# A change to a kernel

A Trainium2 kernel in Tile for eight cores. Each change is traced through the code before it is run; then its result is given, and at the end why.

## The inputs

From the reference program:

~~~python
D_MODEL = 1024
BATCH = 1
SEQ = 1024
DEPTH = 2
CHUNK = 64
N_A_LAYERS = DEPTH // 2
N_B_LAYERS = DEPTH - N_A_LAYERS
HEAD_DIM = 64
MEM_TOKENS = 256
MEM_HEADS = 4
MEM_WIDTH = MEM_HEADS * HEAD_DIM
MIX_WIDTH = D_MODEL
LRU_WIDTH = MIX_WIDTH - MEM_WIDTH
RG_BLOCKS = 8
RG_BLOCK_WIDTH = LRU_WIDTH // RG_BLOCKS
CONV_WIDTH = 4
RG_C = 8.0
SWA_HEADS = LRU_WIDTH // HEAD_DIM
SWA_KV_HEADS = 4
SWA_GROUP = SWA_HEADS // SWA_KV_HEADS
SWA_Q_WIDTH = SWA_HEADS * HEAD_DIM
SWA_KV_WIDTH = SWA_KV_HEADS * HEAD_DIM
WINDOW = 128
WINDOW_CHUNKS = WINDOW // CHUNK
BAND = WINDOW_CHUNKS * CHUNK
D_FF = 4 * D_MODEL
N_BUCKETS = 32
MAX_DISTANCE = 128
EPS = 1e-6
NEG_INF = -1e30
kernel_name = 'yoco_rglru_swa_sink_hybrid'
~~~

The reference program's inputs, by name, type and shape, before any split over the cores:

~~~text
x: bfloat16 [1, 1024, 1024]
mem: bfloat16 [1, 256, 1024]
mem_norm_g: bfloat16 [1024]
mix_norm_g: bfloat16 [2, 1024]
mlp_norm_g: bfloat16 [2, 1024]
w_mem_kv: bfloat16 [2, 1024, 512]
w_out: bfloat16 [2, 1024, 1024]
w1: bfloat16 [2, 1024, 4096]
w2: bfloat16 [2, 4096, 1024]
a_w_in: bfloat16 [1, 1024, 1792]
a_conv_w: bfloat16 [1, 4, 768]
a_conv_b: bfloat16 [1, 768]
a_gx_w: bfloat16 [1, 8, 96, 96]
a_gx_b: bfloat16 [1, 768]
a_ga_w: bfloat16 [1, 8, 96, 96]
a_ga_b: bfloat16 [1, 768]
a_lambda: bfloat16 [1, 768]
kv_norm_g: bfloat16 [1024]
w_kv_shared: bfloat16 [1024, 512]
b_w_in: bfloat16 [1, 1024, 1024]
b_sinks: bfloat16 [1, 12]
rel_bias: bfloat16 [32, 12]
final_norm_g: bfloat16 [1024]
~~~

## The kernel

This version passes the check below. Parts that the changes do not touch are left out, as marked.

~~~python
import numpy as np
from concourse import mybir, bass
from concourse.libnrt import PhysicalAddress, get_dma_mask_from_physical, logical_to_physical_core_id
from concourse.masks import make_identity
BF = mybir.dt.bfloat16
F16 = mybir.dt.float16
F32 = mybir.dt.float32
AF = mybir.ActivationFunctionType
ALU = mybir.AluOpType
AX = mybir.AxisListType
ENG = mybir.EngineType
D = 1024
EPS = 1e-6
FI = 256.0
# ... lines 15 to 33 left out
def _send(cc, arm, dst, src, sem, target):
# ... lines 35 to 37 left out
    cc.remote_dma(dst, src, remote_sem=sem, pid=pa.pnc, routing_id=pa.rid, dma_engine_mask=m)
def _inc(arm, a, b):
    return bin(_mask(arm, a, b)).count("1")
def kernel(tc, ins, outs):
    nc = tc.nc
    V, S, T, G, SP = nc.vector, nc.scalar, nc.tensor, nc.gpsimd, nc.sync
# ... lines 44 to 53 left out
    oh_d = nc.inline_tensor(oh, name="onehot")
    fd = nc.dram_tensor("fbias", [12, 192], BF)
    gath = nc.dram_tensor("gath", [8, 128, 1024], BF)
    with tc.sbuf_pool(name="c", bufs=1) as cp, tc.sbuf_pool(name="w", bufs=1) as wp, \
         tc.sbuf_pool(name="b", bufs=6) as bp, tc.sbuf_pool(name="m", bufs=1) as mp, \
         tc.psum_pool(name="ps", bufs=4) as pp, tc.psum_pool(name="acc", bufs=4) as ap_:
        def ps(shape, dt=F32):
            return pp.tile(shape, dt, name="ps", tag="ps")
        def acc(shape=(128, 4, 128)):
            return [ap_.tile(list(shape), F32, name="acc", tag="acc") for _ in range(2)]
        def big(shape, dt=F32, name="big"):
            return bp.tile(shape, dt, name=name, tag="big")
        ident = cp.tile([128, 128], F16, name="ident")
        identb = cp.tile([128, 128], BF, name="identb")
# ... lines 68 to 70 left out
        swp = cp.tile([128, 128], F16, name="swp")
        dumm = cp.tile([1, 8], F32, name="dumm")
        kvs = cp.tile([128, 256], F16, name="kvs")
        kvg = cp.tile([128, 8, 256], F16, name="kvg")
        pk = cp.tile([128, 12], F32, name="pk")
        pkg = cp.tile([128, 8, 12], F32, name="pkg")
        hown = cp.tile([128, 9, 128], F16, name="hown")
        hoth = cp.tile([128, 9, 128], F16, name="hoth")
        psend = cp.tile([128, 1024], F16, name="psend")
        precv = cp.tile([128, 1024], F16, name="precv")
        ksend = cp.tile([128, 2, 64], F16, name="ksend")
        kh = cp.tile([128, 2, 64], F16, name="kh")
        vown = cp.tile([128, 256], F16, name="vown")
        vb0 = cp.tile([128, 256], F16, name="vb0")
        xown = cp.tile([128, 1024], BF, name="xown", tag="xown")
        xhal = big([3, 1024], BF, name="xhal")
        mt = cp.tile([128, 16], F32, name="mt")
        gr16 = cp.tile([16, 128], BF, name="gr16")
        gr = cp.tile([32, 128], BF, name="gr")
        cw30 = cp.tile([30, 128], BF, name="cw30")
        xrT = cp.tile([128, 6, 131], F16, name="xrT", tag="xrT")
        xcT = cp.tile([128, 6, 128], F16, name="xcT")
        dg = cp.tile([128, 6, 4, 128], BF, name="dg", tag="dg")
        gw = cp.tile([128, 2, 3, 2, 384], BF, name="gw", tag="gw")
        brow = cp.tile([6, 3, 128], BF, name="brow")
        bsel = cp.tile([6, 6, 128], BF, name="bsel")
        onesf = cp.tile([128, 128], F32, name="onesf")
        dgr = mp.tile([128, 128], F32, name="dgr")
        dgh = mp.tile([3, 4], F32, name="dgh")
        st0 = mp.tile([128, 2], F32, name="st0")
        memt = big([128, 2, 1024], BF, name="memt")
        rb = cp.tile([32, 12], BF, name="rb")
        skb = cp.tile([128, 12], BF, name="skb")
        ohf = cp.tile([32, 192], F32, name="ohf")
        ohs = cp.tile([32, 192], BF, name="ohs")
        fsb = cp.tile([12, 192], BF, name="fsb")
        wm = wp.tile([128, 8, 128], BF, name="wm")
        win = wp.tile([128, 8, 1792], BF, name="win", tag="win")
        wo = wp.tile([128, 8, 1024], BF, name="wo", tag="wo")
        gT = cp.tile([128, 48], F32, name="gT")
        gmix0, gmix1, gmem, gmlp0, gmlp1, gkv = (gT[:, 8 * i:8 * i + 8] for i in range(6))
        cwT = cp.tile([128, 30], F32, name="cwT")
        AA = cp.tile([128, 6, 9], F32, name="AA")
        HH = cp.tile([128, 6, 9], F32, name="HH")
        zz = cp.tile([128, 128], F32, name="zz")
        cs = cp.tile([128, 6], F32, name="cs")
        sk8 = cp.tile([128, 12], F32, name="sk8")
        g1 = cp.tile([128, 16], F32, name="g1")
        aw = ins["a_w_in"][0].rearrange("(k p) c -> p k c", p=128)
        def table(func):
            S.activation(dumm[:, 4:5], dumm[:, 0:1], func)
        hist = []
        def sync_dep(inst, on, why):
            tc.add_manual_dep(inst.ins, on.ins.name, mybir.DependencyInfo(mybir.DependencyClass.Sync, mybir.DependencyReason.DATA), reason=why)
        def wdma(out, in_, depth=3, after=None):
            i = SP.dma_start(out=out, in_=in_)
            if len(hist) >= depth:
                sync_dep(i, hist[-depth], "bounded prefetch")
            if after is not None:
                sync_dep(i, after, "prefetch window")
            hist.append(i)
            return i
        def load_w1(l, qs, first=None):
            out = []
            for q in qs:
                t = wp.tile([128, 8, 512], BF, name="w1", tag=f"w1{q}")
                src = ins["w1"][l].rearrange("(k p) c -> p k c", p=128)
                for h in range(2):
                    wdma(t[:, :, h * 256:h * 256 + 256], src[:, :, q * 512 + h * 256:q * 512 + h * 256 + 256], after=first)
                    first = None
                out.append(t)
            return out
        def load_w2(l):
            out = []
            for q in range(4):
                t = wp.tile([128, 4, 1024], BF, name="w2", tag=f"w2{q}")
                for h in range(2):
                    r0_ = q * 512 + h * 256
                    wdma(t[:, 2 * h:2 * h + 2, :], ins["w2"][l, r0_:r0_ + 256, :].rearrange("(k p) c -> p k c", p=128))
                out.append(t)
            return out
# ... lines 152 to 156 left out
        def evac_g(dst, src, g, k0=0, n=8, dve=5):
# ... lines 158 to 168 left out
            r = mp.tile([128, w], F32, name="rb_", tag=tag)
# ... lines 170 to 172 left out
        with tc.manual_schedule(), tc.collective(
                replica_groups=[list(range(8))],
                shared_outs=[kvg[:], pkg[:], hoth[:], precv[:], kh[:], vb0[:], gath[1:8]], sems=14) as cc:
            s_kv, s_rg, s_h0, s_p0, s_hal, s_h1, s_p1, *s_o = cc.sems
            V.memset(gw[:].rearrange("p a b c d -> p (a b c d)").bitcast(F32), 0.0)
            S.dma_start(out=cw30[24:30, :], in_=ins["a_lambda"][0].rearrange("(n c) -> n c", c=128))
            S.dma_start(out=cw30[0:24, :], in_=ins["a_conv_w"][0].rearrange("w (n c) -> (w n) c", c=128))
            S.dma_start(out=gr16[:], in_=ins["mix_norm_g"].rearrange("l (k p) -> (l k) p", p=128))
            SP.dma_start(out=xown[:], in_=ins["x"][0, bass.ds(pid * 128, 128), :])
            pm = ((pid + 7) % 8)
            SP.dma_start(out=xhal[:], in_=ins["x"][0, bass.ds(pm * 128 + 125, 3), :])
# ... lines 184 to 218 stand in the diff
            t = ps([128, 16], BF)
            T.transpose(t[:], gr16[:], identb[0:16, 0:16])
            V.tensor_copy(gT[:, 0:16], t[:])
# ... lines 222 to 229 stand in the diff
            for k in range(8):
                T.transpose(th[:, k, 0:3], xhal[:, k * 128:(k + 1) * 128], identb[0:3, 0:3])
            S.activation(psend[:], xown[:], AF.Square, accum_out=st0[:, 0:1])
            V.scalar_tensor_tensor(precv[0:3, :], xhal[:], 1.0, xhal[:], ALU.mult, ALU.mult, accum_out=st0[0:3, 1:2])
            S.activation(st0[:, 0:1], st0[:, 0:1], AF.Sqrt, scale=1.0 / D, bias=EPS)
            S.activation(st0[0:3, 1:2], st0[0:3, 1:2], AF.Sqrt, scale=1.0 / D, bias=EPS)
            evac_g(hT0[:, :, 3:131], t, gmix0, 0, 8, 8)
            V.tensor_tensor(hT0[:, :, 0:3], th[:, :, 0:3], gmix0.unsqueeze(2).to_broadcast([128, 8, 3]), ALU.mult)
# ... lines 238 to 244 left out
            def xr_bank(b0):
                t = ps([128, 3, 131])
                for i in range(3):
                    c = 768 + (b0 + i) * 128
                    for k in range(8):
                        T.matmul(t[:, i, :], lhsT=win[:, k, c:c + 128], rhs=hT0[:, k, :], start=(k == 0), stop=(k == 7))
                return t
            t0_ = xr_bank(0)
            tr = ps([128, 132])
            T.matmul(tr[:, 3:131], lhsT=onesf[:], rhs=dgr[:], start=True, stop=True)
# ... lines 255 to 260 stand in the diff
            h0n = mp.tile([128, 8, 128], F16, name="h0n", tag="h0n")
            G.tensor_tensor(h0n[:], hT0[:, :, 3:131], r0[:, 3:131].unsqueeze(1).to_broadcast([128, 8, 128]), ALU.mult)
            G.memset(AA[:], 0.0)
            G.memset(HH[:], 0.0)
            G.memset(zz[:], 0.0)
            G.memset(kh[:], 0.0)
            G.memset(vb0[0:64, :], 0.0)
            mn = big([128, 2, 1024], F16, name="mn")
            mnT = big([128, 8, 256], F16, name="mnT")
            ssm_ = mp.tile([128, 2], F32, name="ssm_")
# ... lines 271 to 273 left out
            table(AF.Tanh)
            H = [slice(0, 3), slice(3, 6)]
            for hf in range(2):
                t = ps([128, 3, 128])
                T.matmul(t[:], lhsT=brow[:, 0, :], rhs=bsel[:, H[hf], :], start=True, stop=False, skip_group_check=True)
                for i in range(3):
                    for w in range(4):
# ... lines 281 to 288 stand in the diff
            v = big([128, 6, 128], F32, name="v")
            e2 = mp.tile([128, 6, 128], F16, name="e2", tag="e2")
            b = mp.tile([128, 6, 128], F16, name="b", tag="bb")
            hl = mp.tile([128, 6, 128], F16, name="hl", tag="hl")
            ac = mp.tile([128, 6, 128], F16, name="ac", tag="ac")
            gl = mp.tile([128, 6, 128], F16, name="gl", tag="gl")
            yh = mp.tile([128, 6, 128], F16, name="yh", tag="yh")
            ya = mp.tile([128, 6, 128], F16, name="ya", tag="ya")
            yc = mp.tile([128, 6, 128], F16, name="yc", tag="yc")
            def gates(j, hf):
                tg = ps([128, 3, 128])
                T.matmul(tg[:], lhsT=brow[:, 1 + j, :], rhs=bsel[:, H[hf], :], start=True, stop=False, skip_group_check=True)
                for o in range(3):
                    src = (0, 1) if o == 0 else (0, 1, 2) if o == 1 else (1, 2)
# ... lines 303 to 379 stand in the diff
                return sb
            def mem_soft(sb):
                mx = mp.tile([128, 2, 2], F32, name="mx", tag="mx")
                sm = mp.tile([128, 2, 2], F32, name="sm", tag="sm")
                pe = mp.tile([128, 4, 256], F16, name="pe", tag="h0n")
                for o in range(2):
                    V.tensor_reduce(mx[:, o, :], sb[o][:], axis=AX.X, op=ALU.max)
                    V.tensor_scalar(mx[:, o, :], mx[:, o, :], -0.125, None, ALU.mult)
                    for c in range(2):
                        h = 2 * c + o
                        S.activation(pe[:, h, :], sb[o][:, c, :], AF.Exp, scale=0.125, bias=mx[:, o, c:c + 1], accum_out=sm[:, o, c:c + 1])
                return pe, sm
            def mem_norm(pe, sm):
# ... lines 393 to 399 stand in the diff
                    t = ps([128, 2, 2, 128], F16)
                    for c in range(2):
                        for i in range(2):
                            T.transpose(t[:, c, i, :], pe[:, 2 * c + o, i * 128:(i + 1) * 128], ident[:])
                    if o == 0:
                        S.copy(pT[:, 0:2], t[:])
                    else:
                        V.tensor_copy(pT[:, 2:4], t[:])
                ymT = mp.tile([128, 2, 128], F16, name="ymT", tag="ymT")
                t = ps([128, 2, 128])
                for q, h in enumerate((0, 2, 1, 3)):
                    o = 64 * (h % 2)
                    for i in range(2):
# ... lines 413 to 457 stand in the diff
                    _send(cc, arm, hoth[:], hown[:], s_h, (arm.logical % 8) ^ 1)
# ... lines 459 to 486 stand in the diff
                            T.matmul(B[i][:].rearrange("p a b -> p (a b)"), lhsT=f[:, j, :], rhs=w2[j // 4][:, j % 4, i * 512:i * 512 + 512],
                                     start=(f is foth and j == 0), stop=(f is foth and j == 15), skip_group_check=True)
                        else:
                            for d in range(4):
                                c = (4 * i + d) * 128
                                T.matmul(B[i][:, d, :], lhsT=w2[j // 4][:, j % 4, c:c + 128], rhs=f[:, j, :],
                                         start=(f is foth and j == 0 and d == 0), stop=(f is foth and j == 15), skip_group_check=True)
# ... lines 494 to 502 left out
                cc.wait_inc(s_p, 16, acquire=[precv[:]])
                C = acc()
                for i in range(2):
                    if last:
                        for d in range(4):
                            T.matmul(C[i][:, d, :], lhsT=xh[:, 4 * i + d, :], rhs=identS[:], start=(d == 0), stop=False, skip_group_check=True)
                    else:
                        T.matmul(C[i][:], lhsT=identS[:], rhs=xh[:, 4 * i:4 * i + 4, :], start=True, stop=False, skip_group_check=True)
# ... lines 511 to 516 stand in the diff
            for h in range(3):
                c0, c1 = ((1024, 1536), (0, 512), (512, 1024))[h]
                src = ins["w_kv_shared"] if h == 0 else ins["b_w_in"][0][:, c0:c1]
                wdma(win1[:, :, c0:c1], src.rearrange("(k p) c -> p k c", p=128))
            tp = cp.tile([128, 12, 128], BF, name="tp", tag="gw")
            for h in range(2):
                wdma(tp[64 * h:64 * h + 64], bass.AP(fd, 0, ap=[[1, 64], [192, 12], [1, 128]]))
# ... lines 524 to 533 left out
            G.tensor_scalar(tp[0:64, :, 0:64], tp[0:64, :, 0:64], mt[0:64, 9:10], None, ALU.add)
            hkv = mp.tile([128, 8, 128], F16, name="hkv", tag="hl")
            hT1 = mp.tile([128, 8, 128], F16, name="hT1", tag="ac")
            evac_T(hkv, A, g1[:, 0:8])
            sq = mp.tile([128, 8, 128], BF, name="sq", tag="sq")
            for i in range(2):
                S.activation(sq[:, 4 * i:4 * i + 4, :], A[i][:], AF.Square, scale=FI)
            evac_T(hT1, A, g1[:, 8:16])
            x2h = mp.tile([128, 8, 128], F16, name="x2h", tag="bb")
# ... lines 543 to 551 stand in the diff
            for k in range(8):
                T.matmul(t[:, 128:129], lhsT=sq[:, k, :], rhs=onesb[:, 0:1], start=(k == 0), stop=(k == 7), skip_group_check=True)
# ... lines 554 to 577 stand in the diff
                    _send(cc, arm, kh[:], ksend[:], s_hal, rk + 1)
# ... lines 579 to 584 stand in the diff
                    for k in range(8):
# ... lines 586 to 594 stand in the diff
            T.matmul(t[:], lhsT=swp[:], rhs=KT[:], start=True, stop=True)
            V.tensor_copy(KS[:], t[:])
            PP = cp.tile([128, 2, 12, 128], F16, name="PP", tag="dg")
            P, PT = PP[:, 0], PP[:, 1]
            nm = mp.tile([128, 12], F32, name="nm")
            ssm = mp.tile([128, 12], F32, name="ssm")
            es = mp.tile([128, 12], F32, name="es")
            yT = mp.tile([128, 6, 128], F16, name="yT", tag="yc")
# ... lines 603 to 605 left out
            def swa_scores(bk):
                par = bk % 2
                h0, hs = hsl(bk)
                o = 64 * par
                sb = ps([128, 3, 128])
                T.matmul(sb[:], lhsT=jm[:], rhs=tp[:, hs, :], start=True, stop=False, skip_group_check=True)
                for j in range(3):
                    h = h0 + 2 * j
                    g = h // 3
                    kt = KT if g % 2 == par else KS
                    for c in range(2):
                        T.matmul(sb[64 * c:64 * c + 64, j, :], lhsT=qT[o:o + 64, h // 2, 64 * c:64 * c + 64], rhs=kt[o:o + 64, g // 2, 64 * c:64 * c + 128],
                                 start=False, stop=(j == 2), skip_group_check=True)
                return sb
            def swa_max(bk, sb):
# ... lines 621 to 627 stand in the diff
                    h = h0 + 2 * j
                    S.activation(P[:, h, :], sb[:, j, :], AF.Exp, scale=0.125, bias=nm[:, h:h + 1], accum_out=ssm[:, h:h + 1])
                S.activation(es[:, hs], es[:, hs], AF.Exp)
            def swa_norm(bk):
                h0, hs = hsl(bk)
                V.tensor_tensor(ssm[:, hs], ssm[:, hs], es[:, hs], ALU.add)
                V.reciprocal(ssm[:, hs], ssm[:, hs])
                for j in range(3):
                    h = h0 + 2 * j
                    V.tensor_scalar(P[:, h, :], P[:, h, :], ssm[:, h:h + 1], None, ALU.mult)
            def swa_trans(bk):
                h0, hs = hsl(bk)
# ... lines 640 to 643 left out
            def swa_pv(p):
                t = ps([128, 3, 128])
                for g in (2 * p, 2 * p + 1):
                    for c in range(2):
                        vv = vb0 if c == 0 else vown
                        for h, n in ((3 * g, 2), (3 * g + 1, 1)):
                            o = 64 * (h % 2)
                            j = h // 2 - 3 * p
                            T.matmul(t[o:o + 64, j:j + n, 64 * c:64 * c + 64], lhsT=vv[:, 64 * g:64 * g + 64], rhs=PT[:, h:h + 2 * n - 1:2, 64 * c:64 * c + 64],
                                     start=True, stop=True, skip_group_check=True)
                if p == 0:
                    V.tensor_copy(yT[:, 0:3, :], t[:])
# ... lines 656 to 684 stand in the diff
            A = acc()
            for i in range(2):
                T.matmul(A[i][:], lhsT=ident[:], rhs=x2h[:, 4 * i:4 * i + 4, :], start=True, stop=False, skip_group_check=True)
            for n, y in ((6, ymT[:, 0, :]), (7, ymT[:, 1, :]), (0, yT[:, 0, :]), (1, yT[:, 1, :])):
                for d in range(8):
                    T.matmul(A[d // 4][:, d % 4, :], lhsT=wo1[:, n, d * 128:d * 128 + 128], rhs=y, start=False, stop=False, skip_group_check=True)
# ... lines 691 to 697 left out
            A = mlp(1, A, gmlp1, w1b, w2b, s_h1, s_p1, True)
# ... lines 699 to 711 left out
            for arm in tc.SwitchCoreId([ENG.Pool], n=256):
# ... lines 713 to 715 left out
                else:
                    for q in range(1, 8):
                        cc.wait_inc(s_o[q - 1], _inc(arm, q, 0), acquire=[gath[q]])
# ... lines 719 to 723 left out
~~~

## The check

Each version is built for the chip and then run in the instruction-level simulator with its race detector on. The run must end, and the outputs must be finite and agree with the reference within bounds. A version can fail by a data race, a semaphore race, a deadlock, NaN or inf, wrong values, a read of memory that it has not written, or a refusal by the build. The simulator fills memory that was never written with NaN and refuses most reads of bytes that still belong to an earlier tile. Tile gives a tile its slot at its first write; tiles of one tag take their slots in the order in which the code first writes them, while other ready work may be reordered; a deadlock over slots is found when the kernel is built. The race detector takes semaphore waits and drains, with what follows from them, as order. Queue order serves between TensorE's matmuls and transposes, except in the row-tile case below; on another engine it does not order a compute instruction's write after an earlier compute instruction's read, whatever the distance. It also counts as data races, when nothing orders them, two engines on one PSUM bank and 32-partition quadrant, reads included; two matmuls from different row tiles of one tiling mode into one bank and quadrant; and two Pool instructions in which different Q7 cores both read or both write the same 16 partitions, the cores being counted from each operand's start partition. A wait on an engine's compute instruction covers its earlier compute instructions. Most reads of SBUF or PSUM bytes last written under another tensor's name are refused, padding included.

## Change 1, to the kernel above

~~~diff
--- before.py
+++ after.py
@@ -184,35 +184,39 @@
             SP.dma_start(out=win[:, :, 768:1152], in_=aw[:, :, 768:1152])
             SP.dma_start(out=mt[:], in_=mtab_d[bass.ds(pid, 1), :].to_broadcast([128, 16]))
             SP.dma_start(out=win[:, :, 1152:1536], in_=aw[:, :, 1152:1536])
+            SP.dma_start(out=memt[:], in_=ins["mem"][0].rearrange("(t p) d -> p t d", p=128))
             for j, bn in enumerate(("a_conv_b", "a_ga_b", "a_gx_b")):
                 SP.dma_start(out=brow[:, j, :], in_=ins[bn][0].rearrange("(n c) -> n c", c=128))
-            SP.dma_start(out=memt[:], in_=ins["mem"][0].rearrange("(t p) d -> p t d", p=128))
-            for j, wn in enumerate(("a_ga_w", "a_gx_w")):
+            def load_gate(j, wn):
                 src = ins[wn][0].rearrange("(g m) h k -> m h g k", g=2)
                 for m, i, p0, p1, h0 in ((0, 0, 0, 96, 0), (1, 0, 96, 128, 0), (1, 1, 0, 64, 32), (2, 1, 64, 128, 0), (2, 2, 0, 32, 64), (3, 2, 32, 128, 0)):
                     SP.dma_start(out=gw[p0:p1, j, i, :, 96 * m:96 * m + 96], in_=src[m, h0:h0 + p1 - p0, :, :])
+            load_gate(0, "a_ga_w")
             SP.dma_start(out=wm[:], in_=ins["w_mem_kv"][0].rearrange("(k p) c -> p k c", p=128))
+            load_gate(1, "a_gx_w")
+            SP.dma_start(out=win[:, :, 0:384], in_=aw[:, :, 0:384])
             SP.dma_start(out=gr[0:8, :], in_=ins["mem_norm_g"].rearrange("(k p) -> k p", p=128))
             SP.dma_start(out=gr[8:24, :], in_=ins["mlp_norm_g"].rearrange("l (k p) -> (l k) p", p=128))
             SP.dma_start(out=gr[24:32, :], in_=ins["kv_norm_g"].rearrange("(k p) -> k p", p=128))
-            wdma(win[:, :, 0:384], aw[:, :, 0:384])
             wdma(win[:, :, 384:768], aw[:, :, 384:768])
             wdma(win[:, :, 1536:1792], aw[:, :, 1536:1792])
-            for h in range(4):
-                wdma(wo[:, 2 * h:2 * h + 2, :], ins["w_out"][0, 256 * h:256 * h + 256, :].rearrange("(k p) c -> p k c", p=128), depth=2)
-            wdma(rb[:], ins["rel_bias"][:, :])
-            wdma(skb[:], ins["b_sinks"][0:1, :].to_broadcast([128, 12]))
-            wdma(ohf[:], oh_d[:, :])
-            w1 = load_w1(0, (0,))
+            def load_wo(h, **kw):
+                wdma(wo[:, 2 * h:2 * h + 2, :], ins["w_out"][0, 256 * h:256 * h + 256, :].rearrange("(k p) c -> p k c", p=128), depth=2, **kw)
+            load_wo(0)
+            load_wo(1)
             make_identity(nc, identb[:])
             make_identity(nc, ident[:])
+            G.memset(bsel[:], 0.0)
+            G.affine_select(out=bsel[:], in_=bsel[:], compare_op=ALU.not_equal, fill=1.0, base=0, pattern=[[1, 6], [0, 128]], channel_multiplier=-1)
             V.memset(dumm[:], 1.0)
             V.memset(onesb[:], 1.0)
             V.memset(onesf[:], 1.0)
             table(AF.Sqrt)
-            wps = ps([128, 512])
-            for i in range(17):
-                T.matmul(wps[:, 0:128], lhsT=identb[:], rhs=identb[:], start=True, stop=True)
+            wps = ap_.tile([128, 512], F32, name="acc", tag="acc")
+            def warm(n):
+                for _ in range(n):
+                    T.matmul(wps[:, 0:128], lhsT=identb[:], rhs=identb[:], start=True, stop=True)
+            warm(17)
             t = ps([128, 30], BF)
             T.transpose(t[:], cw30[:], identb[0:30, 0:30])
             V.tensor_copy(cwT[:], t[:])
@@ -222,8 +226,6 @@
             G.tensor_tensor(dg[:, :, :, :],
                             identb[:].unsqueeze(1).unsqueeze(1).to_broadcast([128, 6, 4, 128]),
                             cwT[:, 0:24].rearrange("p (w n) -> p n w", w=4).unsqueeze(3).to_broadcast([128, 6, 4, 128]), ALU.mult)
-            G.memset(bsel[:], 0.0)
-            G.affine_select(out=bsel[:], in_=bsel[:], compare_op=ALU.not_equal, fill=1.0, base=0, pattern=[[1, 6], [0, 128]], channel_multiplier=-1)
             hT0 = cp.tile([128, 8, 131], F16, name="hT0", tag="hT0")
             t = transp(xown, identb, BF)
             th = ps([128, 8, 4], BF)
@@ -255,6 +257,7 @@
             T.matmul(tr[:, 0:3], lhsT=onesf[0:3, :], rhs=dgh[:, 0:3], start=True, stop=True)
             r0 = mp.tile([128, 131], F32, name="r0")
             V.tensor_copy(r0[:], tr[:, 0:131])
+            warm(5)
             t1_ = xr_bank(3)
             for b0, t in ((0, t0_), (3, t1_)):
                 V.tensor_tensor(xrT[:, b0:b0 + 3, :], t[:], r0[:].unsqueeze(1).to_broadcast([128, 3, 131]), ALU.mult)
@@ -281,8 +284,6 @@
                         T.matmul(t[:, i, :], lhsT=dg[:, 3 * hf + i, w, :], rhs=xrT[:, 3 * hf + i, w:w + 128], start=False, stop=(w == 3), skip_group_check=True)
                 V.tensor_copy(xcT[:, H[hf], :], t[:])
             V.reciprocal(ssm_[:], ssm_[:])
-            for i in range(2):
-                V.tensor_scalar(mn[:, i, :], memt[:, i, :], ssm_[:, i:i + 1], None, ALU.mult)
             tx = mp.tile([128, 6, 128], F16, name="tx", tag="tx")
             z = big([128, 6, 128], F32, name="z")
             a = big([128, 6, 128], F32, name="a")
@@ -303,77 +304,92 @@
                     for i in src:
                         T.matmul(tg[:, o, :], lhsT=gw[:, j, i, hf, o * 128:o * 128 + 128], rhs=xcT[:, 3 * hf + i, :], start=False, stop=(i == src[-1]), skip_group_check=True)
                 return tg
+            zs = mp.tile([128, 6], F32, name="zs")
+            tgs = [(gates(0, hf), gates(1, hf)) for hf in range(2)]
+            t = ps([128, 32], BF) if False else ap_.tile([128, 32], BF, name="acc", tag="acc")
+            T.transpose(t[:], gr[:], identb[0:32, 0:32])
             for hf in range(2):
                 sl = H[hf]
-                S.activation(z[:, sl, :], gates(0, hf)[:], AF.Tanh, scale=0.5)
+                S.activation(z[:, sl, :], tgs[hf][0][:], AF.Tanh, scale=0.5)
                 V.scalar_tensor_tensor(z[:, sl, :], z[:, sl, :], 1.0, cs[:, sl].unsqueeze(2).to_broadcast([128, 3, 128]), ALU.add, ALU.mult)
-                S.activation(tx[:, sl, :], gates(1, hf)[:], AF.Tanh, scale=0.5)
-            t = ps([128, 32], BF)
-            T.transpose(t[:], gr[:], identb[0:32, 0:32])
-            V.tensor_copy(gT[:, 16:48], t[:])
+                S.activation(tx[:, sl, :], tgs[hf][1][:], AF.Tanh, scale=0.5)
+                S.activation(a[:, sl, :], z[:, sl, :], AF.Exp)
+                S.activation(v[:, sl, :], z[:, sl, :], AF.Tanh)
+                S.activation(e2[:, sl, :], z[:, sl, :], AF.Exp, scale=2.0)
+                G.tensor_scalar(tx[:, sl, :], tx[:, sl, :], 1.0, None, ALU.add)
+                G.tensor_tensor(tx[:, sl, :], tx[:, sl, :], xcT[:, sl, :], ALU.mult)
+                V.tensor_scalar(mn[:, hf, :], memt[:, hf, :], ssm_[:, hf:hf + 1], None, ALU.mult)
+                V.tensor_reduce(zs[:, sl], z[:, sl, :], axis=AX.X, op=ALU.add)
+                if hf == 0:
+                    V.tensor_copy(gT[:, 16:48], t[:])
+            S.activation(pk[:, 0:6], zs[:], AF.Exp)
+            table(AF.Sqrt)
+            wmg = mp.tile([128, 8, 128], F16, name="wmg", tag="yc")
+            G.tensor_tensor(wmg[:], wm[:], gmem.unsqueeze(2).to_broadcast([128, 8, 128]), ALU.mult)
             tm = [transp(mn[:, i, :], ident, F16) for i in range(2)]
             for hf in range(2):
                 sl = H[hf]
-                S.activation(a[:, sl, :], z[:, sl, :], AF.Exp)
-                S.activation(v[:, sl, :], z[:, sl, :], AF.Tanh)
-                G.tensor_tensor(e2[:, sl, :], a[:, sl, :], a[:, sl, :], ALU.mult)
-            for hf in range(2):
-                sl = H[hf]
-                V.scalar_tensor_tensor(tx[:, sl, :], tx[:, sl, :], 1.0, xcT[:, sl, :], ALU.add, ALU.mult)
-                for n in range(3 * hf, 3 * hf + 3):
-                    V.tensor_tensor_scan(ac[:, n, :], a[:, n, :], zz[:], 1.0, ALU.mult, ALU.add)
                 V.scalar_tensor_tensor(v[:, sl, :], e2[:, sl, :], 1.0, v[:, sl, :], ALU.add, ALU.mult)
             for i in range(2):
                 sl = H[i]
                 S.activation(e2[:, sl, :], v[:, sl, :], AF.Sqrt, scale=-0.25)
-                V.tensor_tensor(mnT[:, 0:5, i * 128:(i + 1) * 128], tm[i][:, 0:5, :], gmem[:, 0:5].unsqueeze(2).to_broadcast([128, 5, 128]), ALU.mult)
             for i in range(2):
-                for k in range(5, 8):
-                    S.activation(mnT[:, k, i * 128:(i + 1) * 128], tm[i][:, k, :], AF.Copy, scale=gmem[:, k:k + 1])
+                S.copy(mnT[:, :, i * 128:(i + 1) * 128], tm[i][:])
             for hf in range(2):
                 sl = H[hf]
                 V.tensor_tensor(b[:, sl, :], e2[:, sl, :], tx[:, sl, :], ALU.mult)
                 for n in range(3 * hf, 3 * hf + 3):
                     V.tensor_tensor_scan(hl[:, n, :], a[:, n, :], b[:, n, :], 0.0, ALU.mult, ALU.add)
-            tkv = ps([128, 256])
-            for k in range(8):
-                T.matmul(tkv[:], lhsT=wm[:, k, :], rhs=mnT[:, k, :], start=(k == 0), stop=(k == 7))
-            S.copy(kvs[:], tkv[:])
-            inc1 = cc.remote_dma_broadcast_einops(kvg[:], kvs[:], remote_sem=s_kv, repeat="R p f -> S p R f")
-            V.tensor_copy(pk[:, 0:6], ac[:, :, 127])
             pki = V.tensor_copy(pk[:, 6:12], hl[:, :, 127])
             inc = cc.remote_dma_broadcast_einops(pkg[:], pk[:], remote_sem=s_rg, repeat="R p f -> S p R f")
-            cc.wait_inc(s_kv, inc1, acquire=[kvg[:]])
-            cc.wait_inc(s_rg, inc, acquire=[pkg[:]])
+            for n in range(6):
+                V.tensor_tensor_scan(ac[:, n, :], a[:, n, :], zz[:], 1.0, ALU.mult, ALU.add)
+            load_wo(2, after=pki)
+            load_wo(3)
+            w1 = load_w1(0, range(4))
+            w2 = load_w2(0)
+            wdma(rb[:], ins["rel_bias"][:, :])
+            wdma(skb[:], ins["b_sinks"][0:1, :].to_broadcast([128, 12]))
+            wdma(ohf[:], oh_d[:, :])
+            tgt = []
             for hf in range(2):
                 t = ps([128, 3, 128])
                 for i in range(3):
                     c = (hf * 3 + i) * 128
                     for k in range(8):
                         T.matmul(t[:, i, :], lhsT=win[:, k, c:c + 128], rhs=h0n[:, k, :], start=(k == 0), stop=(k == 7))
-                S.activation(gl[:, H[hf], :], t[:], AF.Gelu_apprx_tanh)
+                tgt.append(t)
+            tkv = ap_.tile([128, 256], F32, name="acc", tag="acc")
+            for k in range(8):
+                T.matmul(tkv[:], lhsT=wmg[:, k, :], rhs=mnT[:, k, :], start=(k == 0), stop=(k == 7))
+            S.copy(kvs[:], tkv[:])
+            inc1 = cc.remote_dma_broadcast_einops(kvg[:], kvs[:], remote_sem=s_kv, repeat="R p f -> S p R f")
+            cc.wait_inc(s_rg, inc, acquire=[pkg[:]])
+            cc.wait_inc(s_kv, inc1, acquire=[kvg[:]])
+            for hf in range(2):
+                S.activation(gl[:, H[hf], :], tgt[hf][:], AF.Gelu_apprx_tanh)
             qm = mp.tile([128, 2, 128], F16, name="qm", tag="qm")
             t = ps([128, 2, 128])
             for c in range(2):
                 for k in range(8):
                     T.matmul(t[:, c, :], lhsT=win[:, k, 1536 + c * 128:1664 + c * 128], rhs=h0n[:, k, :], start=(k == 0), stop=(k == 7))
+            S.copy(qm[:], t[:])
             table(AF.Exp)
-            V.tensor_tensor(yh[:], gl[:], hl[:], ALU.mult)
-            V.tensor_copy(qm[:], t[:])
-            V.tensor_tensor(ya[:], gl[:], ac[:], ALU.mult)
             V.tensor_scalar(g1[:, 0:8], gkv, FI, None, ALU.mult)
             V.tensor_scalar(g1[:, 8:16], gmix1, FI, None, ALU.mult)
             V.tensor_scalar(identS[:], ident[:], 1.0 / FI, None, ALU.mult)
+            V.tensor_copy(swp[:, 0:64], ident[:, 64:128])
+            V.tensor_copy(swp[:, 64:128], ident[:, 0:64])
             def mem_values(l):
-                vm = mp.tile([128, 2, 2, 128], F16, name="vm", tag="vm")
+                vm = mp.tile([128, 2, 2, 128], F16, name="vm", tag=f"vm{l}")
                 t = ps([128, 2, 2, 128], F16)
                 for i in range(2):
                     for c in range(2):
                         T.transpose(t[:, i, c, :], kvg[:, 4 * l + 2 + c, i * 128:(i + 1) * 128], ident[:])
-                V.tensor_copy(vm[:], t[:])
+                S.copy(vm[:], t[:])
                 return vm
             def mem_scores(l, qm):
-                sb = [ps([128, 2, 256]) for _ in range(2)]
+                sb = [ap_.tile([128, 2, 256], F32, name="acc", tag="acc") for _ in range(2)]
                 for h in range(4):
                     o = 64 * (h % 2)
                     T.matmul(sb[h % 2][:, h // 2, :], lhsT=qm[o:o + 64, h // 2, :], rhs=kvg[o:o + 64, 4 * l + h // 2, :], start=True, stop=True)
@@ -393,7 +409,7 @@
                 for o in range(2):
                     V.reciprocal(sm[:, o, :], sm[:, o, :])
                     for c in range(2):
-                        V.tensor_scalar(pe[:, 2 * c + o, :], pe[:, 2 * c + o, :], sm[:, o, c:c + 1], None, ALU.mult)
+                        (G if o else V).tensor_scalar(pe[:, 2 * c + o, :], pe[:, 2 * c + o, :], sm[:, o, c:c + 1], None, ALU.mult)
             def mem_out(pe, vm):
                 pT = mp.tile([128, 4, 2, 128], F16, name="pT", tag="yh")
                 for o in range(2):
@@ -413,45 +429,52 @@
                         T.matmul(t[o:o + 64, h // 2, :], lhsT=vm[:, i, h // 2, o:o + 64], rhs=pT[:, q, i, :], start=(i == 0), stop=(i == 1), skip_group_check=True)
                 S.copy(ymT[:], t[:])
                 return ymT
-            A = acc()
+            m8 = mt[:, 0:8].unsqueeze(1).to_broadcast([128, 6, 8])
+            V.scalar_tensor_tensor(AA[:, :, 1:9], pkg[:, :, 0:6].rearrange("p r n -> p n r"), -1.0, m8, ALU.add, ALU.mult)
+            V.tensor_tensor(HH[:, :, 1:9], pkg[:, :, 6:12].rearrange("p r n -> p n r"), m8, ALU.mult)
+            V.tensor_scalar(AA[:, :, 1:9], AA[:, :, 1:9], 1.0, None, ALU.add)
+            V.tensor_tensor_scan(HH[:].rearrange("p n s -> p (n s)"), AA[:].rearrange("p n s -> p (n s)"), HH[:].rearrange("p n s -> p (n s)"), 0.0, ALU.mult, ALU.add)
+            for hf in range(2):
+                for n in range(3 * hf, 3 * hf + 3):
+                    V.scalar_tensor_tensor(ya[:, n, :], ac[:, n, :], HH[:, n, 8:9], hl[:, n, :], ALU.mult, ALU.add)
+                V.tensor_tensor(yh[:, H[hf], :], ya[:, H[hf], :], gl[:, H[hf], :], ALU.mult)
+            sb = mem_scores(0, qm)
+            pe, sm = mem_soft(sb)
+            vm = mem_values(0)
+            A = [ps([128, 4, 128]) for _ in range(2)]
             for d in range(8):
                 T.matmul(A[d // 4][:, d % 4, :], lhsT=xown[:, d * 128:d * 128 + 128], rhs=identb[:], start=(d % 4 == 0), stop=False, skip_group_check=True)
             def w_out0(n, rhs, ds, stop=False):
                 for d in ds:
                     T.matmul(A[d // 4][:, d % 4, :], lhsT=wo[:, n, d * 128:d * 128 + 128], rhs=rhs, start=False, stop=stop, skip_group_check=True)
-            for n in range(2):
+            for n in range(6):
                 w_out0(n, yh[:, n, :], range(8))
-            sb = mem_scores(0, qm)
-            pe, sm = mem_soft(sb)
-            for n in range(2, 6):
-                w_out0(n, yh[:, n, :], range(8))
-            vm = mem_values(0)
             mem_norm(pe, sm)
-            m8 = mt[:, 0:8].unsqueeze(1).to_broadcast([128, 6, 8])
-            V.scalar_tensor_tensor(AA[:, :, 1:9], pkg[:, :, 0:6].rearrange("p r n -> p n r"), -1.0, m8, ALU.add, ALU.mult)
-            V.tensor_tensor(HH[:, :, 1:9], pkg[:, :, 6:12].rearrange("p r n -> p n r"), m8, ALU.mult)
-            V.tensor_scalar(AA[:, :, 1:9], AA[:, :, 1:9], 1.0, None, ALU.add)
-            V.tensor_tensor_scan(HH[:].rearrange("p n s -> p (n s)"), AA[:].rearrange("p n s -> p (n s)"), HH[:].rearrange("p n s -> p (n s)"), 0.0, ALU.mult, ALU.add)
-            for n in range(6):
-                V.tensor_scalar(yc[:, n, :], ya[:, n, :], HH[:, n, 8:9], None, ALU.mult)
             ymT = mem_out(pe, vm)
             table(AF.Sqrt)
-            for n in range(6):
-                w_out0(n, yc[:, n, :], range(4))
-            for c in range(2):
-                w_out0(6 + c, ymT[:, c, :], range(4), stop=(c == 1))
-            for n in range(6):
-                w_out0(n, yc[:, n, :], range(4, 8))
-            for c in range(2):
-                w_out0(6 + c, ymT[:, c, :], range(4, 8), stop=(c == 1))
-            w1 = w1 + load_w1(0, (1, 2, 3), pki)
-            w2 = load_w2(0)
+            for i in range(2):
+                for c in range(2):
+                    w_out0(6 + c, ymT[:, c, :], range(4 * i, 4 * i + 4), stop=(c == 1))
             def mlp(l, A, g, w1, w2, s_h, s_p, last):
                 evac_T(hown, A, g)
                 xh = mp.tile([128, 8, 128], F16, name="xh", tag=("tx", "e2")[l])
                 sq = mp.tile([128, 8, 128], BF, name="sq", tag="sq")
                 for i in range(2):
                     S.activation(sq[:, 4 * i:4 * i + 4, :], A[i][:], AF.Square)
+                def up_q(src, q, ks, t=None):
+                    if t is None:
+                        t = ps([128, 4, 128])
+                    for k in ks:
+                        for i in range(4):
+                            T.matmul(t[:, i, :], lhsT=w1[q][:, k, i * 128:(i + 1) * 128], rhs=src[:, k, :], start=(k == 0 and i == 0), stop=(k == 7), skip_group_check=True)
+                    return t
+                def relu_q(src, f, q, t):
+                    rl = mp.tile([128, 4, 128], F16, name="rl", tag="rl", bufs=2)
+                    S.activation(rl[:], t[:], AF.Relu, scale=0.25)
+                    V.tensor_tensor(rl[:], rl[:], src[:, 8, :].unsqueeze(1).to_broadcast([128, 4, 128]), ALU.mult)
+                    V.tensor_tensor(f[:, 4 * q:4 * q + 4, :], rl[:], rl[:], ALU.mult)
+                t0 = up_q(hown, 0, range(4))
+                up_q(hown, 0, range(4, 8), t0)
                 r = rstd_bcast(sq, 128, "rm")
                 V.tensor_scalar(hown[:, 8, :], r[:], 0.25, None, ALU.mult)
                 for arm in tc.SwitchCoreId([ENG.Pool], n=128):
@@ -459,28 +482,21 @@
                 cc.wait_inc(s_h, 16, acquire=[hoth[:]])
                 S.copy(xh[:, 0:4, :], A[0][:])
                 V.tensor_copy(xh[:, 4:8, :], A[1][:])
-                def up(src, name):
-                    f = big([128, 16, 128], F16, name=name)
-                    for q in range(4):
-                        t = ps([128, 4, 128])
-                        for i in range(4):
-                            for k in range(8):
-                                T.matmul(t[:, i, :], lhsT=w1[q][:, k, i * 128:(i + 1) * 128], rhs=src[:, k, :], start=(k == 0), stop=(k == 7))
-                        rl = mp.tile([128, 4, 128], F16, name="rl", tag="rl", bufs=2)
-                        S.activation(rl[:], t[:], AF.Relu, scale=0.25)
-                        V.tensor_tensor(rl[:], rl[:], src[:, 8, :].unsqueeze(1).to_broadcast([128, 4, 128]), ALU.mult)
-                        V.tensor_tensor(f[:, 4 * q:4 * q + 4, :], rl[:], rl[:], ALU.mult)
-                    return f
-                fown = up(hown, "fown")
+                fown = big([128, 16, 128], F16, name="fown")
+                foth = big([128, 16, 128], F16, name="foth")
+                relu_q(hown, fown, 0, t0)
                 if l == 0:
                     V.tensor_scalar(sk8[:], skb[:], -1.0, None, ALU.mult)
-                    V.tensor_copy(swp[:, 0:64], ident[:, 64:128])
-                    V.tensor_copy(swp[:, 64:128], ident[:, 0:64])
                     V.tensor_copy(ohs[:], ohf[:])
+                    vm1.append(mem_values(1))
+                for q in range(1, 4):
+                    relu_q(hown, fown, q, up_q(hown, q, range(8)))
+                for q in range(4):
+                    relu_q(hoth, foth, q, up_q(hoth, q, range(8)))
+                if l == 0:
                     t = ps([12, 192])
                     T.matmul(t[:], lhsT=rb[:], rhs=ohs[:], start=True, stop=True)
                     V.tensor_copy(fsb[:], t[:])
-                foth = up(hoth, "foth")
                 def down(f, B, i):
                     for j in range(16):
                         if last:
@@ -511,6 +527,7 @@
                     down(fown, C, i)
                     T.matmul(C[i][:].rearrange("p a b -> p (a b)"), lhsT=ident[:], rhs=precv[:, i * 512:i * 512 + 512], start=False, stop=True, skip_group_check=True)
                 return C
+            vm1 = []
             A = mlp(0, A, gmlp0, w1, w2, s_h0, s_p0, False)
             wdma(fd[:, :], fsb[:])
             win1 = wp.tile([128, 8, 1536], BF, name="win1", tag="win")
@@ -543,9 +560,13 @@
             S.activation(x2h[:, 0:4, :], A[0][:], AF.Copy, scale=FI)
             KT = mp.tile([128, 2, 192], F16, name="KT")
             tk = ps([128, 2, 128])
-            for p in range(2):
-                for k in range(8):
-                    T.matmul(tk[:, p, :], lhsT=win1[:, k, 1024 + p * 128:1152 + p * 128], rhs=hkv[:, k, :], start=(k == 0), stop=(k == 7))
+            tv = ps([128, 256])
+            for kk in (range(4), range(4, 8)):
+                for k in kk:
+                    for p in range(2):
+                        T.matmul(tk[:, p, :], lhsT=win1[:, k, 1024 + p * 128:1152 + p * 128], rhs=hkv[:, k, :], start=(k == 0 and p == 0), stop=(k == 7), skip_group_check=True)
+                for k in kk:
+                    T.matmul(tv[:], lhsT=hkv[:, k, :], rhs=win1[:, k, 1280:1536], start=(k == 0), stop=(k == 7), skip_group_check=True)
             t = ps([128, 129])
             for k in range(8):
                 T.matmul(t[:, 0:128], lhsT=onesb[:], rhs=sq[:, k, :], start=(k == 0), stop=(k == 7), skip_group_check=True)
@@ -554,24 +575,14 @@
             r1 = mp.tile([128, 129], F32, name="r1", tag="rm")
             S.activation(r1[:], t[:], AF.Sqrt, scale=1.0 / D, bias=EPS)
             table(AF.Exp)
-            S.activation(x2h[:, 4:8, :], A[1][:], AF.Copy, scale=FI)
             V.reciprocal(r1[:], r1[:])
             rc = r1[:, 128:129]
-            tv = ps([128, 256])
-            for k in range(8):
-                T.matmul(tv[:], lhsT=hkv[:, k, :], rhs=win1[:, k, 1280:1536], start=(k == 0), stop=(k == 7), skip_group_check=True)
             def rb_(n):
                 return r1[:, 0:128].unsqueeze(1).to_broadcast([128, n, 128])
             V.tensor_tensor(KT[:, :, 64:192], tk[:], rb_(2), ALU.mult)
-            V.tensor_copy(ksend[:], KT[:, :, 128:192])
+            G.tensor_copy(ksend[:], KT[:, :, 128:192])
             S.activation(vown[:], tv[:], AF.Copy, scale=rc)
-            qm = mp.tile([128, 2, 128], F16, name="qm", tag="qm")
-            qT = mp.tile([128, 6, 128], F16, name="qT", tag="ya")
-            t = ps([128, 2, 128])
-            for c in range(2):
-                for k in range(8):
-                    T.matmul(t[:, c, :], lhsT=win1[:, k, 768 + c * 128:896 + c * 128], rhs=hT1[:, k, :], start=(k == 0), stop=(k == 7))
-            V.tensor_tensor(qm[:], t[:], rb_(2), ALU.mult)
+            S.activation(x2h[:, 4:8, :], A[1][:], AF.Copy, scale=FI)
             for arm in tc.SwitchCoreId([ENG.Pool], n=256):
                 rk = arm.logical % 8
                 if rk < 7:
@@ -579,6 +590,8 @@
                     _send(cc, arm, vb0[0:64, :], vown[64:128, :], s_hal, rk + 1)
                 if rk > 0:
                     cc.wait_inc(s_hal, 2 * _inc(arm, rk - 1, rk), acquire=[kh[:], vb0[:]])
+            qm = mp.tile([128, 2, 128], F16, name="qm", tag="qm")
+            qT = mp.tile([128, 6, 128], F16, name="qT", tag="ya")
             def q_bank(p):
                 t = ps([128, 3, 128])
                 for j in range(3):
@@ -586,9 +599,16 @@
                         T.matmul(t[:, j, :], lhsT=win1[:, k, (3 * p + j) * 128:(3 * p + j) * 128 + 128], rhs=hT1[:, k, :], start=(k == 0), stop=(k == 7))
                 V.tensor_tensor(qT[:, 3 * p:3 * p + 3, :], t[:], rb_(3), ALU.mult)
             q_bank(0)
+            t = ps([128, 2, 128])
+            for c in range(2):
+                for k in range(8):
+                    T.matmul(t[:, c, :], lhsT=win1[:, k, 768 + c * 128:896 + c * 128], rhs=hT1[:, k, :], start=(k == 0), stop=(k == 7))
+            V.tensor_tensor(qm[:], t[:], rb_(2), ALU.mult)
+            q_bank(1)
+            t = ps([128, 256])
+            T.matmul(t[64:128, :], lhsT=ident[0:64, 0:64], rhs=vown[0:64, :], start=True, stop=True)
+            S.copy(vb0[64:128, :], t[64:128, :])
             sbm = mem_scores(1, qm)
-            q_bank(1)
-            pe, sm = mem_soft(sbm)
             KS = mp.tile([128, 2, 192], F16, name="KS")
             V.tensor_copy(KT[:, :, 0:64], kh[:])
             t = ps([128, 2, 192])
@@ -621,7 +641,7 @@
                 h0, hs = hsl(bk)
                 V.tensor_reduce(nm[:, hs], sb[:], axis=AX.X, op=ALU.max)
                 V.scalar_tensor_tensor(nm[:, hs], nm[:, hs], -0.125, sk8[:, hs], ALU.mult, ALU.min)
-                V.tensor_tensor(es[:, hs], nm[:, hs], sk8[:, hs], ALU.subtract)
+                G.tensor_tensor(es[:, hs], nm[:, hs], sk8[:, hs], ALU.subtract)
             def swa_exp(bk, sb):
                 h0, hs = hsl(bk)
                 for j in range(3):
@@ -656,29 +676,26 @@
                 else:
                     V.tensor_copy(yT[:, 3:6, :], t[:])
             s0 = swa_scores(0)
+            s1 = swa_scores(1)
             swa_max(0, s0)
-            s1 = swa_scores(1)
-            mem_norm(pe, sm)
             swa_exp(0, s0)
             swa_max(1, s1)
-            vm = mem_values(1)
+            swa_exp(1, s1)
+            pe, sm = mem_soft(sbm)
             s2 = swa_scores(2)
-            swa_exp(1, s1)
+            s3 = swa_scores(3)
             swa_norm(0)
             swa_max(2, s2)
-            ymT = mem_out(pe, vm)
-            s3 = swa_scores(3)
+            swa_exp(2, s2)
+            swa_norm(1)
             swa_max(3, s3)
             swa_trans(0)
-            swa_exp(2, s2)
-            swa_norm(1)
-            t = ps([128, 256])
-            T.matmul(t[64:128, :], lhsT=ident[0:64, 0:64], rhs=vown[0:64, :], start=True, stop=True)
-            V.tensor_copy(vb0[64:128, :], t[64:128, :])
+            swa_exp(3, s3)
+            mem_norm(pe, sm)
             swa_trans(1)
-            swa_exp(3, s3)
+            swa_pv(0)
+            ymT = mem_out(pe, vm1[0])
             swa_norm(2)
-            swa_pv(0)
             swa_trans(2)
             swa_norm(3)
             table(AF.Sqrt)
~~~

### Trace

1. Hunks in order.
 - Setup: `memt`, `gw`, `wm` and `win` loads are reordered, `load_wo` replaces the `wo` loop, `bsel` moves up, and `wps` moves to tag "acc".
 - `warm(5)` is added; the `bsel` lines leave their old place; the `mn` scaling moves.
 - RG-LRU: four `gates` tiles come first, with new `zs` and `wmg` (tag "yc"); `pk[:, 0:6]` comes from an Exp; `tkv` and the scores go to "acc"; `vm` gets tags "vm0" and "vm1".
 - `mem_norm` uses Pool for o=1.
 - Carry: `ya` and `yh` absorb the old `yc` term, and `A` takes two "ps" banks.
 - `mlp`: `up_q`/`relu_q` replace `up`, and `mem_values(1)` runs inside.
 - Layer 1: `tk`/`tv` interleave; `ksend` and `es` go to Pool; `vb0[64:128]` is filled earlier; the attention calls are reordered.

2. Setup DMAs. `load_wo(2, after=pki)` stalls SP until a VectorE copy. Does that copy need a DMA behind it? `gw`, `wm`, `gr` and all of `win` are issued earlier on SP, and `wo` quarters 2 and 3, `w1`, `w2`, `rb`, `skb` and `ohf` are read only after the carry. With `depth=2`, `load_wo(0)` waits on `hist[-2]`, the `win` 384:768 load. No cycle.

3. "ps" slots (4). `tgs` holds four gate tiles at once, and no fifth "ps" tile is written before `S.activation(z[:, sl, :], tgs[hf][0][:], ...)` frees the first. Their neighbour, the `gr` transpose, uses "acc". `tm` takes two freed slots and `tgt` the next two; `qm` follows when `S.copy(mnT...)` frees `tm`. `A` takes slots freed by the Gelu. In `mem_out`, `A` plus two transposes make four, and the third waits for `S.copy(pT[:, 0:2], t[:])`, which needs nothing later.

4. `mlp` on layer 0 holds `A` (2), `t0` (1) and probably one for `rstd_bcast`, whose lines are left out: four at most. `relu_q(hown, fown, 0, t0)` frees one, and the `xh` copies free `A`. The "acc" order is `wps`, `gr`, `tkv`, `sb` x2, then `B` and `C`; `sb` reuses the first slot after `warm(5)`, long finished. On layer 1, `sbm` takes two slots while the returned `C` holds two until `x2h`, `sq` and the `evac_T` calls have read it. The next `acc()` gets those back.

5. PSUM flags. `up_q` uses `start=(k == 0 and i == 0)`: the first matmul clears the 2 KiB bank's bits, i=1..3 at k=0 find clear bits and overwrite, and k=1..7 add. The Trainium skill's PSUM page gives this as the first idiom for groups sharing a bank. `tk` does the same with p=0; `tv` has its own bank, so the interleave is harmless.

6. Arithmetic. `zs` sums `z` over 128 positions in fp32; exp of the sum is the product of `a`, which `ac[:, :, 127]` held. With `v = tanh(z)` and `e2 = exp(2z)`, `(e2+1)*v` is exp(2z)-1, and Sqrt with scale -0.25 gives half of sqrt(1-a²). `(tx+1)*xcT` is unchanged, on Pool. `ya = ac*HH+hl` times `gl` equals the former two terms. Folding `gmem` into `wmg` is the same product, and `gT[:, 16:48]` is written at hf=0 before it. Values hold.

7. New Pool operands. `tx`, `wmg`, `pe`, `ksend` and `es` are all SBUF, all start at partition 0, and `sm` is a [128,1] fp32 scalar. No PSUM operand reaches Pool, and each core keeps its own partitions.

8. "big" slots (6). First writes run `xhal`, `memt`, `mn`, `z`, `a`, `v`, then `mnT` into a slot freed by `xhal`; `fown` and `foth` come after `memt` and `z` die.

9. Cross-core. Both broadcasts are issued before both waits, on separate semaphores. Reads of `hoth` still precede the layer's partial-sum exchange. `vm1 = []` is bound before `mlp(0, ...)` runs.

10. SBUF space: new bytes are `vm1` 1024, tag "yc" from 1536 to 2048 (+512, `wmg` is 8*128*2), and `zs` 24 padded to 32. That is 1568. Is there room?
 - Pool w: `wm` 2048, `win` 28672, `wo` 16384, `w1` 4*8192, `w2` 4*8192 = 112640.
 - Pool b: 6*4096 = 24576.

11. Pool c, padded to 32 bytes. Five 128-wide matrices (`ident`, `identb`, `onesb`, `identS`, `jm`; the last three are used but declared out of sight) 1280, `swp` 256, `dumm` 32, `kvs`+`kvg` 4608, `pk`+`pkg` 448, `hown`+`hoth` 4608, `psend`+`precv` 4096, `ksend`+`kh` 512, `vown`+`vb0` 1024: 16864. `xown` 2048, `mt` 64, `gr16`/`gr`/`cw30` 768, `xrT` 1600, `xcT` 1536, `dg` 6144, `gw` 9216: 38240. `brow` 768, `bsel` 1536, `onesf` 512, `rb`+`skb` 64, `ohf` 768, `ohs`+`fsb` 768, `gT` 192, `cwT` 128, `AA`+`HH` 448, `zz` 512, `cs` 32, `sk8`+`g1` 128, `hT0` 2112: 46208.

12. Pool m. `dgr`, `dgh`, `st0`, `ssm_` 608; `r0` 544; nine tags of 2048 ("h0n", "tx", "e2", "bb", "hl", "ac", "yh", "yc", "sq") 18432; "gl"+"ya" 3072; `zs` 32; `qm`+`ymT` 1024; `vm0`+`vm1` 2048; `mx`+`sm` 64; `rl` 2*1024; "rm" 544; `KT`+`KS` 1536; `nm`, `ssm`, `es` 192: 30144.

13. Sum: 112640+24576+46208+30144 = 213568. The skill's SBUF page gives 224 KiB less a 16 KiB descriptor scratch, about 208 KiB, or 212992. The total is 576 over; without padding it stays roughly 250 over. Before the change it was 212000, which fits by 992. All four pools are open together and tags are distinct, so no printed line recovers the bytes. The reserve is stated as approximate, which leaves doubt.

14. Weighing: ordering, slots and values close. The one finding is the extra 1568 bytes, led by `tag=f"vm{l}"` and the larger "yc" slot. It would be met at build time, before any run. Forecast: the build probably refuses for space; if the real limit is a little higher, the version should pass.

Verdict before the run: the build refuses it (chance of passing: 44 in 100).

### Result

The version was refused by the build.

~~~text
ValueError: Not enough space for pool "m" with 29.46875 kb per partition, max_allocated=0 in MemoryType.SB. There was 28.28125 kb per partition left
Pool allocated at kernel.py:75
~~~

## Trying a fix

Steps 10 to 13 found it: pool "m" needs 29.46875 kb, 30176 bytes, against 28.28125 kb, 28960. The 1216 missing exceed `vm1`'s 1024 alone, so the 512 that `wmg` adds to "yc" is taken back too; "vm" and "sq" are free then.

~~~diff
--- before.py
+++ after.py
@@ -325,5 +325,5 @@
             S.activation(pk[:, 0:6], zs[:], AF.Exp)
             table(AF.Sqrt)
-            wmg = mp.tile([128, 8, 128], F16, name="wmg", tag="yc")
+            wmg = mp.tile([128, 8, 128], F16, name="wmg", tag="sq")
             G.tensor_tensor(wmg[:], wm[:], gmem.unsqueeze(2).to_broadcast([128, 8, 128]), ALU.mult)
             tm = [transp(mn[:, i, :], ident, F16) for i in range(2)]
@@ -382,5 +382,5 @@
             V.tensor_copy(swp[:, 64:128], ident[:, 0:64])
             def mem_values(l):
-                vm = mp.tile([128, 2, 2, 128], F16, name="vm", tag=f"vm{l}")
+                vm = mp.tile([128, 2, 2, 128], F16, name="vm", tag="vm")
                 t = ps([128, 2, 2, 128], F16)
                 for i in range(2):
~~~

Pool "m" falls by 1536 to 28640 bytes, 320 under the limit. The second `vm` is written in `mlp(0, ...)`, after `mem_out` has read the first; `sq` is written there too, after the `tkv` matmuls have read `wmg`. Neither wait needs later work, so no slot cycle arises. The remaining risk is a race or PSUM fault that the refusal hid; slots and values recount cleanly, which favours a pass. Chance of passing: 77 in 100.

The patched version passed the check.

The pass confirms that pool "m" fits once both slots are shared, and that the ordering and values hold for the check; it was not run on a chip. By the message's numbers neither line alone would do, since they save 1024 and 512 of the 1216 bytes. The 320 spare bytes are computed from the message, not shown by the pass. The patch cures the fault. It gives up `vm`'s separate slot per layer, while `wmg` stays. "yh" looks like another place for `wmg`, untested. Left-out lines could also use "sq".

## Why change 1 failed

In one pool the slots of distinct tags, if their tiles are not placed with `offset=`, add up, a tag's slot is as large as its largest tile, and the pool must fit in what the earlier pools leave. The rule comes from the language and the message. Before the change both layers' `vm` shared one tag and `yc` and `yT` were the printed tiles of "yc", so the pool still fitted, with 352 bytes spare. The change adds 1024 bytes for the second `vm` slot, 512 for "yc" and 32 for `zs`: 1568 in all, which is 1216 more than the room.

On a chip. The build refuses this version, so no program exists and nothing reaches a chip.

The trace in hindsight. The verdict was right. Steps 10 to 13 decided it, and step 10's 1568 bytes hold on recount.

Step 12, "30144": the printed tiles do add to that, but the message's figure is 32 bytes larger, so those lie in left-out lines.

Step 13, "576 over": the true excess is 1216. "fits by 992": the true room before the change was 352. With a limit of about 208 KiB the other pools hold about 184,000, against the trace's 183424; which left-out lines hold the difference is not shown.

Step 11 guessed the sizes of `onesb`, `identS` and `jm`, and step 4 guessed at `rstd_bcast`. The result settles the doubt in step 13 only in that the version does not fit; the limit itself is not printed. The slot, ordering and value checks never ran on the refused version. The patched version passed them, with `vm` and `wmg` in other slots.

To carry over. When a change adds a tag, splits a tag in two or puts a tile larger than the slot under an existing tag in a nearly full SBUF, add the slot growth in padded bytes, times the tag's `bufs`, and compare it with the remaining space.
